# Two-layer modulated trunk: gated depthwise convolution, then bidirectional state-space block

A Trainium2 kernel in Tile, and a series of changes to it. Each change is traced through the code, then its result is given.

The kernel keeps the residual stream as eight [128, 640] tiles in pool `gp` and runs two layers over it, each gated by modulation vectors that `ada_block` computes. Dense products run on TensorE as three float32r matmuls over high and low halves that `split_w`, `modulate` and the output stages produce. Layer 0 in pool `l0` is a gated 31-tap depthwise convolution with layer norm; layer 1 in pool `l1` is a bidirectional chunked state-space block over four groups, written as the generators `phase_x`, `phase_bc`, `phase_z`, `phase_b` and `out2`. The PSUM pool `l1ps` has three tags: `mm` with two double-bank slots, `b` with three banks and `tr` with one. Dependencies between tiles order the engines, and each tag hands its slots out in code order as earlier tiles are released.

## The inputs

The reference program's inputs, by name, type and shape:

~~~text
x_prompt: float32 [1, 128, 1024]
x_sample: float32 [1, 512, 1024]
state_fwd: float32 [1, 1, 32, 64, 128]
state_bwd: float32 [1, 1, 32, 64, 128]
c: float32 [1, 1024]
c_ctx: float32 [1024]
ada_w: float32 [2, 1024, 3072]
ada_b: float32 [2, 3072]
norm_g: float32 [2, 1024]
conv_w_in: float32 [1, 1024, 6144]
conv_b_in: float32 [1, 6144]
conv_w_dw: float32 [1, 31, 2048]
conv_b_dw: float32 [1, 2048]
conv_ln_g: float32 [1, 2048]
conv_ln_b: float32 [1, 2048]
conv_w_out: float32 [1, 2048, 1024]
ssd_w_in: float32 [1, 1024, 5184]
ssd_w_conv: float32 [1, 5, 3072]
ssd_b_conv: float32 [1, 3072]
ssd_dt_bias_f: float32 [1, 32]
ssd_dt_bias_b: float32 [1, 32]
ssd_a_log_f: float32 [1, 32]
ssd_a_log_b: float32 [1, 32]
ssd_d: float32 [1, 32]
ssd_norm_g: float32 [1, 2048]
ssd_w_out: float32 [1, 2048, 1024]
final_norm_g: float32 [1024]
~~~

## The kernel

This version passes the check below.

~~~python
from contextlib import ExitStack
import concourse.bass as bass
import concourse.tile as tile
from concourse import mybir
from concourse._compat import with_exitstack
F32 = mybir.dt.float32
F32R = mybir.dt.float32r
I32 = mybir.dt.int32
AF = mybir.ActivationFunctionType
ALU = mybir.AluOpType
P = 128
NT = 640
NP = 128
HN = 320
KD = 8
EPS = 1e-6
CK = 31
NH = 32
NG = 4
PW = 642
_C = {}
_n = 0
for _name, _w in (
    ("ng0", 8), ("ng1", 8), ("fg", 8), ("b_in", 48), ("w_dw", 16 * CK), ("b_dw", 16),
    ("ln_g", 16), ("ln_b", 16), ("ada_b", 48), ("cond", 16), ("w_c", 24 * 5), ("b_c", 24),
    ("sn_g", 16), ("dtb", 1), ("alog", 1), ("sel", 2), ("eye", 128), ("d", 32),
):
    _C[_name] = (_n, _n + _w)
    _n += _w
NCST = _n
@with_exitstack
def trunk(ctx: ExitStack, tc: tile.TileContext, a: dict):
    nc = tc.nc
    PSUM = bass.MemoryType.PSUM
    gp = ctx.enter_context(tc.tile_pool(name="gp", bufs=1))
    dr = ctx.enter_context(tc.tile_pool(name="dr", bufs=1, space=bass.MemoryType.DRAM))
    V, S, G, T = nc.vector, nc.scalar, nc.gpsimd, nc.tensor
    cst = gp.tile([P, NCST], F32, name="cst")
    nc.sync.dma_start(out=cst, in_=a["cst"])
    def c(name, i=0, n=1):
        o = _C[name][0] + i
        return cst[:, o : o + n]
    eye = c("eye", 0, 128)
    ones = gp.tile([P, P], F32, name="ones")
    V.memset(ones, 1.0)
    epsb = gp.tile([P, 1], F32, name="epsb")
    V.memset(epsb, EPS)
    x = []
    for k in range(KD):
        t = gp.tile([P, NT], F32, name=f"x{k}")
        nc.sync.dma_start(out=t, in_=a["x"][:, k, :])
        x.append(t)
    def split_w(src, n, sub, pool=gp, bufs=(2, 3, 3)):
        wf = pool.tile([P, 1024], F32, tag="wf", bufs=bufs[0], name="wf")
        nc.sync.dma_start(out=wf[:, :n], in_=src)
        wh = pool.tile([P, 1024], F32R, tag="wh", bufs=bufs[1], name="wh")
        S.copy(out=wh[:, :n], in_=wf[:, :n])
        wl = pool.tile([P, 1024], F32R, tag="wl", bufs=bufs[2], name="wl")
        sub.tensor_sub(out=wl[:, :n], in0=wf[:, :n], in1=wh[:, :n].bitcast(F32))
        return wh, wl
    sc32 = gp.tile([P, KD, 2], F32, name="sc32")
    S.activation(out=sc32, in_=c("cond", 0, 16).rearrange("p (k c) -> p k c", c=2), func=AF.Silu)
    scr = gp.tile([P, KD, 4], F32R, name="scr")
    S.copy(out=scr[:, :, 0:2], in_=sc32)
    V.tensor_sub(out=scr[:, :, 2:4], in0=sc32, in1=scr[:, :, 0:2].bitcast(F32))
    mod = [gp.tile([P, 24, 2], F32, name=f"mod{l}") for l in range(2)]
    def ada_block(l, q, ptile, sub, **kw):
        ps = ptile("ada_ps")
        for kh in range(2):
            wh, wl = split_w(a["w_ada"][l, q, kh], 1024, sub, **kw)
            for k4 in range(4):
                k = kh * 4 + k4
                T.matmul(ps[0:4, 0:256], lhsT=scr[:, k, :], rhs=wh[:, k4 * 256 : k4 * 256 + 256], start=k == 0, stop=False)
                T.matmul(ps[0:4, 0:256], lhsT=scr[:, k, :], rhs=wl[:, k4 * 256 : k4 * 256 + 256], start=False, stop=k == 7)
        row = gp.tile([4, 256], F32, tag="ada_row", bufs=1, name="ada_row")
        V.tensor_copy(out=row, in_=ps[0:4, 0:256])
        ps2 = ptile("ada_ps2")
        for j in range(2):
            T.matmul(ps2[:, 2 * j : 2 * j + 2], lhsT=row[:, j * 128 : j * 128 + 128], rhs=c("sel", 0, 2)[0:4, :], start=True, stop=True)
        for j in range(2):
            V.tensor_scalar(out=mod[l][:, 2 * q + j, :], in0=ps2[:, 2 * j : 2 * j + 2], scalar1=c("ada_b", 24 * l + 2 * q + j), scalar2=None, op0=ALU.add)
    gsc = [gp.tile([P, KD, 2], F32, name=f"gsc{l}") for l in range(2)]
    def ada_scale(l, k):
        V.tensor_scalar(out=gsc[l][:, k, :], in0=mod[l][:, 8 + k, :], scalar1=1.0, scalar2=c(f"ng{l}", k), op0=ALU.add, op1=ALU.mult)
    def dense(ps, wh, wl, wcol, hi, lo, k, first, last):
        ws, wls = wh[:, wcol : wcol + 128], wl[:, wcol : wcol + 128]
        for n, (w, h) in enumerate(((ws, hi), (ws, lo), (wls, hi))):
            for b in range(2):
                T.matmul(ps[:, b, 0:HN], lhsT=w, rhs=h[:, b * HN : b * HN + HN], start=first and n == 0, stop=last and n == 2)
    EVEN = ((0, HN, 0), (HN, NT, 0))
    ODD = ((0, 384, 0), (384, NT, 128))
    def dense_all(ps, wh, wl, tiles, wofs, banks=EVEN):
        nk = len(tiles)
        for b, (t0, t1, at) in enumerate(banks):
            for k, (hi, lo) in enumerate(tiles):
                ws, wls = wh[:, wofs[k] : wofs[k] + 128], wl[:, wofs[k] : wofs[k] + 128]
                for n, (w, t) in enumerate(((ws, hi), (ws, lo), (wls, hi))):
                    T.matmul(ps[:, b, at : at + t1 - t0], lhsT=w, rhs=t[:, t0:t1], start=k == 0 and n == 0, stop=k == nk - 1 and n == 2)
    SEGS = ((0, slice(0, 64)), (1, slice(64, HN)))
    def halves(t):
        return t.rearrange("p (b n) -> p b n", b=2)
    def gated_residual(l, m, ps):
        for cd, sl in SEGS:
            xv = halves(x[m])[:, :, sl]
            V.scalar_tensor_tensor(out=xv, in0=ps[:, :, sl], scalar=mod[l][:, 16 + m, cd : cd + 1], in1=xv, op0=ALU.mult, op1=ALU.add)
    def rms_rstd(tiles, ptile, ttile):
        acc = ttile("rms_acc")
        S.activation(out=acc, in_=tiles[0], func=AF.Square)
        for k in range(1, KD):
            sq = ttile("rms_sq")
            S.activation(out=sq, in_=tiles[k], func=AF.Square)
            V.tensor_add(out=acc, in0=acc, in1=sq)
        rs = ttile("rms_rs")
        for b in range(2):
            ps = ptile("rms_ps")
            T.matmul(ps[:, 0:HN], lhsT=ones, rhs=acc[:, b * HN : b * HN + HN], start=True, stop=True)
            S.activation(out=rs[:, b * HN : b * HN + HN], in_=ps[:, 0:HN], func=AF.Sqrt, scale=1.0 / 1024, bias=epsb)
            V.reciprocal(out=rs[:, b * HN : b * HN + HN], in_=rs[:, b * HN : b * HN + HN])
        return rs
    def hbuf(name, dt=F32R):
        return gp.tile([P, NT], dt, tag="hT", bufs=16, name=name)
    def modulate(l, k, rs, ttile):
        t = ttile("modt")
        V.tensor_mul(out=t, in0=x[k], in1=rs)
        o = ttile("modo") if l else t
        for cd, sl in SEGS:
            tv = halves(t)[:, :, sl]
            ov = tv if l == 0 else halves(o[:, 0:NP] if cd == 0 else o[:, NP:NT])
            V.tensor_scalar(out=ov, in0=tv, scalar1=gsc[l][:, k, cd : cd + 1], scalar2=mod[l][:, k, cd : cd + 1], op0=ALU.mult, op1=ALU.add)
        hi, lo = hbuf("h_hi"), hbuf("h_lo")
        S.copy(out=hi, in_=o)
        V.tensor_sub(out=lo, in0=o, in1=hi.bitcast(F32))
        return hi, lo
    first = {}
    h = []
    pa_ctx = ExitStack()
    pp = pa_ctx.enter_context(tc.tile_pool(name="l0ps", bufs=1, space=PSUM))
    def pada(name):
        return pp.tile([P, 2, 512], F32, tag="mm", bufs=2, name=name)[:, 0, :]
    def mm(name):
        return pp.tile([P, 2, 512], F32, tag="mm", bufs=2, name=name)
    with tc.tile_pool(name="sp", bufs=1) as sp, tc.tile_pool(name="sps", bufs=1, space=PSUM) as sps:
        def pst(name):
            return sps.tile([P, 512], F32, tag="ada", bufs=4, name=name)
        def stt(name):
            return sp.tile([P, NT], F32, tag="st", bufs=6, name=name)
        rs0 = rms_rstd(x, pst, stt)
        first = [(g, mm(f"u{g}_")) for g in (16, 0)]
        wfirst = []
        for q in range(4):
            kw = dict(pool=sp, bufs=(4, 3, 3))
            ada_block(0, 4 + q, pst, V, **kw)
            ada_block(0, q, pst, V, **kw)
            if q == 0:
                wfirst = [split_w(a["w_in1"][g], 1024, G) for g, _ in first]
            for k in (2 * q, 2 * q + 1):
                ada_scale(0, k)
                h.append(modulate(0, k, rs0, stt))
                for (g, ps), (wh, wl) in zip(first, wfirst):
                    dense(ps, wh, wl, k * 128, *h[k], k, k == 0, k == 7)
    cvp = pa_ctx.enter_context(tc.tile_pool(name="cvps", bufs=1, space=PSUM))
    with tc.tile_pool(name="l0", bufs=1) as lp:
        def cs(name, dt=F32):
            return lp.tile([P, NT], dt, tag="cs", bufs=32, name=name)
        s1 = lp.tile([P, NT], F32, name="s1")
        s2 = lp.tile([P, NT], F32, name="s2")
        def in_tile(mt):
            ps = mm(f"u{mt}_")
            wh, wl = split_w(a["w_in1"][mt], 1024, G)
            dense_all(ps, wh, wl, h, [k * 128 for k in range(KD)])
            return ps
        cv = [None] * 16
        eb = []
        for i in range(4):
            t = lp.tile([P, 2, 30], F32, name=f"eb{i}")
            G.memset(t, 0.0)
            eb.append(t)
        def gate(i, psg, psa):
            sg = lp.tile([P, NT], F32, tag="tm", bufs=2, name="sg")
            S.activation(out=halves(sg), in_=psg[:, :, 0:HN], func=AF.Sigmoid, bias=c("b_in", 16 + i))
            v = lp.tile([P, NT], F32, tag="v", bufs=4, name="v")
            V.scalar_tensor_tensor(out=halves(v), in0=psa[:, :, 0:HN], scalar=c("b_in", i), in1=halves(sg), op0=ALU.add, op1=ALU.mult)
            return i, v
        def w_dw(i, tap):
            return c("w_dw", i * CK + tap)
        def rows(t):
            return t.rearrange("p (r w) -> p r w", w=64)
        def conv(items, npool):
            order = sorted((t for t in range(CK) if t != 15), key=lambda t: -abs(t - 15))
            late, taps = order[:npool], order[npool:]
            accs = [cvp.tile([P, 1024], F32, tag="cva", bufs=2, name="cva")[:, 0:NT] for _ in items]
            for (i, v), acc in zip(items, accs):
                S.activation(out=acc, in_=v, func=AF.Identity, scale=w_dw(i, 15), bias=c("b_dw", i))
            for tap in taps:
                d = tap - 15
                lo, hi = max(0, -d), min(64, 64 - d)
                for (i, v), acc in zip(items, accs):
                    V.scalar_tensor_tensor(out=rows(acc)[:, :, lo:hi], in0=rows(v)[:, :, lo + d : hi + d], scalar=w_dw(i, tap), in1=rows(acc)[:, :, lo:hi], op0=ALU.mult, op1=ALU.add)
            for (i, v), acc in zip(items, accs):
                out = cv[i]
                e = eb[i % 4]
                S.copy(out=e[:, 0, 14:29], in_=v[:, HN : HN + 15])
                S.copy(out=e[:, 1, 0:15], in_=v[:, 49:64])
                ea = e[:, :, :]
                win = bass.AP(tensor=ea.tensor, offset=ea.offset, ap=[list(ea.ap[0]), [30, 2], [1, 15], [1, 15]])
                wa = w_dw(i, 16)
                wv = bass.AP(tensor=wa.tensor, offset=wa.offset, ap=[list(wa.ap[0]), [-16, 2], [1, 15], [0, 15]])
                pr = lp.tile([P, 2, 15, 15], F32, tag="pr", bufs=1, name="seam")
                G.tensor_tensor(out=pr, in0=win, in1=wv, op=ALU.mult)
                for a0, a1, n in ((0, 8, 7), (0, 4, 4), (0, 2, 2), (0, 1, 1)):
                    G.tensor_add(out=pr[:, :, a0 : a0 + n, :], in0=pr[:, :, a0 : a0 + n, :], in1=pr[:, :, a1 : a1 + n, :])
                tps = []
                for tap in late:
                    d = tap - 15
                    lo, hi = max(0, -d), min(64, 64 - d)
                    tp = lp.tile([P, 10, 51], F32, tag="tp", bufs=3, name="tp")
                    S.activation(out=tp[:, :, 0 : hi - lo], in_=rows(v)[:, :, lo + d : hi + d], func=AF.Copy, scale=w_dw(i, tap))
                    tps.append((tp, lo, hi))
                S.copy(out=out, in_=acc)
                for tp, lo, hi in tps:
                    G.tensor_add(out=rows(out)[:, :, lo:hi], in0=rows(out)[:, :, lo:hi], in1=tp[:, :, 0 : hi - lo])
                oa = out[:, 49:64]
                seam = bass.AP(tensor=oa.tensor, offset=oa.offset, ap=[list(oa.ap[0]), [HN - 49, 2], [1, 15]])
                G.tensor_add(out=seam, in0=seam, in1=pr[:, :, 0, :])
        def ln_sums(i):
            out = cv[i]
            if i == 0:
                G.tensor_copy(out=s1, in_=out)
                S.activation(out=s2, in_=out, func=AF.Square)
            else:
                G.tensor_add(out=s1, in0=s1, in1=out)
                sq = lp.tile([P, NT], F32, tag="tm", bufs=2, name="sq")
                S.activation(out=sq, in_=out, func=AF.Square)
                G.tensor_add(out=s2, in0=s2, in1=sq)
        sz = [None] * 16
        def gated(i):
            if i == 0:
                psg, psa = first[0][1], first[1][1]
            else:
                psg, psa = in_tile(16 + i), in_tile(i)
            return gate(i, psg, psa)
        items = [gated(0), gated(1)]
        for i in range(16):
            if i < 14:
                items.append(gated(i + 2))
            cv[i] = cs(f"cv{i}")
            conv([items[i]], 4 if i < 14 else 0)
            if i % 2:
                for j in (i - 1, i):
                    ps = in_tile(32 + j)
                    sz[j] = cs(f"sz{j}")
                    S.activation(out=halves(sz[j]), in_=ps[:, :, 0:HN], func=AF.Silu, bias=c("b_in", 32 + j))
            ln_sums(i)
            if i % 4 == 3:
                ada_block(0, 8 + i // 4, pada, G)
        for q in range(8):
            ada_block(1, q, pada, V)
        for k in range(KD):
            ada_scale(1, k)
        mu = lp.tile([P, NT], F32, tag="tm", bufs=2, name="mu")
        rl = lp.tile([P, NT], F32, tag="tm", bufs=2, name="rl")
        for b in range(2):
            sl = slice(b * HN, b * HN + HN)
            p1 = pada("p1")
            T.matmul(p1[:, 0:HN], lhsT=ones, rhs=s1[:, sl], start=True, stop=True)
            p2 = pada("p2")
            T.matmul(p2[:, 0:HN], lhsT=ones, rhs=s2[:, sl], start=True, stop=True)
            S.mul(out=mu[:, sl], in_=p1[:, 0:HN], mul=1.0 / 2048)
            V.tensor_mul(out=rl[:, sl], in0=mu[:, sl], in1=mu[:, sl])
            V.scalar_tensor_tensor(out=rl[:, sl], in0=p2[:, 0:HN], scalar=1.0 / 2048, in1=rl[:, sl], op0=ALU.mult, op1=ALU.subtract)
            V.tensor_scalar(out=rl[:, sl], in0=rl[:, sl], scalar1=0.0, scalar2=None, op0=ALU.max)
            S.activation(out=rl[:, sl], in_=rl[:, sl], func=AF.Sqrt, bias=epsb)
            V.reciprocal(out=rl[:, sl], in_=rl[:, sl])
        yh, yl = [], []
        for i in range(16):
            t = cv[i]
            V.tensor_sub(out=t, in0=t, in1=mu)
            V.tensor_mul(out=t, in0=t, in1=rl)
            S.activation(out=t, in_=t, func=AF.Silu, scale=c("ln_g", i), bias=c("ln_b", i))
            G.tensor_mul(out=sz[i], in0=sz[i], in1=t)
            hi = hbuf("y_hi")
            S.copy(out=hi, in_=sz[i])
            lo = cs("y_lo", F32R)
            V.tensor_sub(out=lo, in0=sz[i], in1=hi.bitcast(F32))
            yh.append(hi)
            yl.append(lo)
        pa_ctx.close()
        po1 = pa_ctx.enter_context(tc.tile_pool(name="o1ps", bufs=1, space=PSUM))
        def mm(name):
            return po1.tile([P, 2, 512], F32, tag="mm", bufs=4, name=name)
        for pi, (m0, nm) in enumerate(((0, 3), (3, 3), (6, 2))):
            pss = [mm(f"o{m0 + j}_") for j in range(nm)]
            for kp in range(8):
                wh, wl = split_w(a[f"w_out1_{pi}"][kp], 2 * nm * 128, G)
                for k2 in range(2):
                    k = 2 * kp + k2
                    for j in range(nm):
                        dense(pss[j], wh, wl, (k2 * nm + j) * 128, yh[k], yl[k], k, k == 0, k == 15)
            for j in range(nm):
                m = m0 + j
                gated_residual(0, m, pss[j])
    pa_ctx.close()
    with tc.tile_pool(name="l1", bufs=1) as lp, tc.tile_pool(name="l1ps", bufs=1, space=PSUM) as pp:
        def pm(name):
            return pp.tile([P, 512], F32, tag="b", bufs=3, name=name)
        def mm(name):
            return pp.tile([P, 2, 512], F32, tag="mm", bufs=2, name=name)
        def t2k(name):
            return lp.tile([P, 656], F32, tag="t2k", bufs=3, name=name)
        def tnt(name):
            return t2k(name)[:, 0:NT]
        rs1 = rms_rstd(x, pm, tnt)
        h = [modulate(1, k, rs1, tnt) for k in range(KD)]
        if "dbg_x1" in a:
            for k in range(KD):
                nc.sync.dma_start(out=a["dbg_x1"][:, k, :], in_=x[k])
        def in_tile(name, src):
            ps = mm(name)
            wh, wl = split_w(src, 1024, V)
            dense_all(ps, wh, wl, h, [k * 128 for k in range(KD)], ODD)
            return ps
        for q in range(8, 12):
            ada_block(1, q, pm, V)
        msk = lp.tile([P, P], I32, name="msk")
        nc.sync.dma_start(out=msk, in_=a["msk"])
        R = slice(0, 64)
        colt = [lp.tile([P, 5, P], F32, name=f"cols{n}") for n in (1, 2)]
        cols1, cols2 = ([t[:, ch, :] for ch in range(5)] for t in colt)
        decb = lp.tile([P, 64, 5], F32, name="decb")
        acd = dr.tile([64, NT], F32, name="acd")
        decd = dr.tile([64, 5], F32, name="decd")
        if True:
            pdt = in_tile("dt", a["w_dt"])
            def tr(name):
                if name in ("xr", "rp", "e", "q"):
                    return lp.tile([P, NT], F32, tag="yhl", bufs=4, name=name)
                return lp.tile([P, NT], F32, tag="gf", bufs=5, name=name)
            xr, rp, e, q, t, u = (tr(n) for n in ("xr", "rp", "e", "q", "t", "u"))
            xr, rp, e, q, t, u = (z[R, :] for z in (xr, rp, e, q, t, u))
            S.activation(out=xr[:, 0:NP], in_=pdt[R, 0, 0:NP], func=AF.Identity, bias=c("dtb")[R, :])
            S.activation(out=halves(xr[:, NP:NT]), in_=pdt[R, :, 128:384], func=AF.Identity, bias=c("dtb")[R, :])
            V.tensor_scalar(out=rp, in0=xr, scalar1=0.0, scalar2=None, op0=ALU.max)
            V.scalar_tensor_tensor(out=e, in0=xr, scalar=-1.0, in1=xr, op0=ALU.mult, op1=ALU.min)
            S.activation(out=e, in_=e, func=AF.Exp)
            V.tensor_scalar(out=q, in0=e, scalar1=2.0, scalar2=None, op0=ALU.add)
            V.reciprocal(out=q, in_=q)
            V.tensor_mul(out=t, in0=e, in1=q)
            V.tensor_mul(out=t, in0=t, in1=t)
            V.tensor_scalar(out=u, in0=t, scalar1=1.0 / 17, scalar2=None, op0=ALU.mult)
            for n in (15, 13, 11, 9, 7, 5, 3):
                V.scalar_tensor_tensor(out=u, in0=u, scalar=1.0 / n, in1=t, op0=ALU.add, op1=ALU.mult)
            V.tensor_scalar(out=u, in0=u, scalar1=1.0, scalar2=2.0, op0=ALU.add, op1=ALU.mult)
            V.tensor_mul(out=q, in0=q, in1=u)
            V.tensor_mul(out=e, in0=e, in1=q)
            V.tensor_add(out=e, in0=e, in1=rp)
            S.activation(out=u, in_=rp, func=AF.Exp, scale=-1.0)
            V.tensor_mul(out=u, in0=u, in1=q)
            V.tensor_add(out=u, in0=u, in1=rp)
            S.activation(out=u, in_=u, func=AF.Ln)
            V.scalar_tensor_tensor(out=u, in0=xr, scalar=0.0, in1=u, op0=ALU.min, op1=ALU.add)
            an = lp.tile([P, 1], F32, name="an")
            S.activation(out=an[R, :], in_=c("alog")[R, :], func=AF.Exp)
            V.tensor_scalar(out=q, in0=e, scalar1=an[R, :], scalar2=-1.0, op0=ALU.mult, op1=ALU.mult)
            V.memset(t, 1.0)
            t5 = t.rearrange("p (c l) -> p c l", l=128)
            V.memset(t5[0:32, :, 0:1], 0.0)
            V.memset(t5[32:64, :, 127:128], 0.0)
            ac = rp
            V.tensor_tensor_scan(out=ac[0:32, :], data0=t[0:32, :], data1=q[0:32, :], initial=0.0, op0=ALU.mult, op1=ALU.add)
            V.tensor_tensor_scan(out=ac[32:64, ::-1], data0=t[32:64, ::-1], data1=q[32:64, ::-1], initial=0.0, op0=ALU.mult, op1=ALU.add)
            nc.sync.dma_start(out=acd, in_=ac)
            stk1 = tr("stk1")
            stk2 = tr("stk2")
            V.tensor_sub(out=stk1[0:64, :], in0=ac, in1=u)
            ea = xr
            S.activation(out=ea, in_=ac, func=AF.Exp)
            V.tensor_copy(out=stk1[64:128, :], in_=ea)
            a5 = ac.rearrange("p (c l) -> p c l", l=128)
            w5 = t.rearrange("p (c l) -> p c l", l=128)
            V.tensor_sub(out=w5[0:32], in0=a5[0:32, :, 127:128].broadcast_to([32, 5, 128]), in1=a5[0:32])
            V.tensor_sub(out=w5[32:64], in0=a5[32:64, :, 0:1].broadcast_to([32, 5, 128]), in1=a5[32:64])
            S.activation(out=t, in_=t, func=AF.Exp)
            V.tensor_mul(out=stk2[0:64, :], in0=t, in1=e)
            V.tensor_copy(out=stk2[64:128, :], in_=e)
            e5 = ea.rearrange("p (c l) -> p c l", l=128)
            de = lp.tile([P, 5], F32, name="de")
            V.tensor_copy(out=de[0:32, :], in_=e5[0:32, :, 127])
            V.tensor_copy(out=de[32:64, :], in_=e5[32:64, :, 0])
            nc.sync.dma_start(out=decd, in_=de[0:64, :])
            nc.sync.dma_start(out=decb, in_=decd.unsqueeze(0).broadcast_to([P, 64, 5]))
            for stk, cols in ((stk1, colt[0]), (stk2, colt[1])):
                for c0, c1 in ((1, 5), (0, 1)):
                    pt = pp.tile([P, 512], F32, tag="tr", bufs=1, name="pt")
                    for ch in range(c0, c1):
                        T.transpose(pt[:, (ch - c0) * 128 : (ch - c0) * 128 + 128], stk[:, ch * 128 : ch * 128 + 128], eye)
                    S.copy(out=cols[:, c0:c1, :], in_=pt[:, 0 : (c1 - c0) * 128].rearrange("p (c n) -> p c n", n=128))
        up = []
        for i in range(2):
            t = lp.tile([P, 646], F32, name=f"up{i}")
            G.memset(t[:, 0:2], 0.0)
            G.memset(t[:, 130:132], 0.0)
            G.memset(t[:, 644:646], 0.0)
            up.append(t)
        nup = [0]
        def xbc(name, j, tag, bufs):
            ps = in_tile(name, a["w_xbc"][j])
            u = up[nup[0] % 2]
            nup[0] += 1
            S.copy(out=u[:, 2:130], in_=ps[:, 0, 0:NP])
            S.copy(out=halves(u[:, 132:644]), in_=ps[:, :, 128:384])
            acc = t2k("cacc")[:, 0:PW]
            S.activation(out=acc, in_=u[:, 0:PW], func=AF.Identity, scale=c("w_c", j * 5), bias=c("b_c", j))
            for d in range(1, 5):
                V.scalar_tensor_tensor(out=acc, in0=u[:, d : d + PW], scalar=c("w_c", j * 5 + d), in1=acc, op0=ALU.mult, op1=ALU.add)
            o = lp.tile([P, PW], F32, tag=tag, bufs=bufs, name=name)
            S.activation(out=o, in_=acc, func=AF.Silu)
            return o
        def cofs(ch):
            return 0 if ch == 0 else 2 + ch * 128
        D8 = lambda ap: ap.rearrange("p (h q) -> p h q", h=8)
        def bc64(cols, o):
            return cols[:, o : o + 8].unsqueeze(2).broadcast_to([P, 8, 64])
        grp = {}
        def to_tokens(src, dst):
            for c0, c1 in ((1, 5), (0, 1)):
                pt = pp.tile([P, 512], F32, tag="tr", bufs=1, name="ptx")
                for ch in range(c0, c1):
                    T.transpose(pt[:, (ch - c0) * 128 : (ch - c0) * 128 + 128], src[:, cofs(ch) : cofs(ch) + 128], eye)
                S.copy(out=dst[:, c0:c1, :], in_=pt[:, 0 : (c1 - c0) * 128].rearrange("p (c n) -> p c n", n=128))
        def phase_x(g):
            xt = lp.tile([P, 5, 512], F32, tag="xt", bufs=2, name="xt")
            grp[g] = dict(xt=[xt[:, ch, :] for ch in range(5)])
            for j in range(4):
                xs = xbc("xs", 4 * g + j, "xs", 1)
                to_tokens(xs, xt[:, :, j * 128 : j * 128 + 128])
                yield
        def phase_bc(g):
            B = xbc("B", 16 + g, "bc", 2)
            Bt = lp.tile([P, 5, 128], F32, tag="Bt", bufs=1, name="Bt")
            to_tokens(B, Bt)
            yield
            C = xbc("C", 20 + g, "bc", 2)
            grp[g].update(B=B, Bt=Bt, C=C)
            yield
        last_tr = {}
        def phase_z(g):
            hold = ExitStack()
            zt = lp.tile([P, 5, 512], F32, tag="zs", bufs=1, name="zs")
            zs = grp[g]["zs"] = [zt[:, ch, :] for ch in range(5)]
            for hf in range(2):
                ws = [split_w(a["w_z"][2 * g + hf, kh], 1024, V) for kh in range(2)]
                for ch in range(5):
                    ps = pm("pz")
                    if g and ch == 0 and hf == 0:
                        hold.enter_context(tc.issue_after(last_tr[g - 1].ins))
                    for k in range(KD):
                        wh, wl = ws[k // 4]
                        o = (k % 4) * 256
                        for n, (st, mv) in enumerate(((h[k][0], wh), (h[k][0], wl), (h[k][1], wh))):
                            T.matmul(ps[:, 0:256], lhsT=st[:, ch * 128 : ch * 128 + 128], rhs=mv[:, o : o + 256], start=k == 0 and n == 0, stop=k == 7 and n == 2)
                    hold.close()
                    S.activation(out=zs[ch][:, hf * 256 : hf * 256 + 256], in_=ps[:, 0:256], func=AF.Silu)
                    if ch % 2:
                        yield
                yield
        def phase_b(g):
            xt, B, Bt, C = (grp[g][n] for n in ("xt", "B", "Bt", "C"))
            o8 = 8 * g
            sf, sb = {}, {}
            for st, key, c0 in ((sf, "st_f", 1), (sb, "st_b", 4)):
                st[c0] = lp.tile([P, 512], F32, tag="st", bufs=7, name=f"{key}{c0}")
                nc.sync.dma_start(out=st[c0], in_=a[key][g])
            def chunk_state(ch, back):
                xw = lp.tile([P, 512], F32, tag="xw", bufs=2, name="xw")
                G.tensor_mul(out=D8(xw), in0=D8(xt[ch]), in1=bc64(cols2[ch], 32 * back + o8))
                ps = pp.tile([P, 512], F32, tag="b", bufs=3, name="pst")
                T.matmul(ps, lhsT=Bt[:, ch, :], rhs=xw, start=True, stop=True)
                return ps
            def chain(step, back):
                st = sb if back else sf
                ch = 4 - step if back else 1 + step
                nx = ch - 1 if back else ch + 1
                ps = chunk_state(ch, back)
                st[nx] = lp.tile([P, 512], F32, tag="st", bufs=7, name="stn")
                dec = decb[:, 32 * back + o8 : 32 * back + o8 + 8, ch].unsqueeze(2).broadcast_to([P, 8, 64])
                G.tensor_mul(out=D8(st[nx]), in0=D8(st[ch]), in1=dec)
                V.tensor_add(out=st[nx], in0=st[nx], in1=ps)
            def final_prompt(back):
                ps = chunk_state(0, back)
                o = lp.tile([P, 512], F32, tag="st", bufs=7, name="stp")
                S.copy(out=o, in_=ps)
                nc.sync.dma_start(out=a["o_st"][back, g], in_=o)
            ssq = lp.tile([P, 5], F32, tag="ssq", bufs=2, name="ssq")
            def chunk_y(ch):
                l0 = cofs(ch)
                gfs = []
                for hq in range(2):
                    gf = lp.tile([P, 4, 128], F32, tag="gf", bufs=5, name="gf")
                    gb = lp.tile([P, 4, 128], F32, tag="gf", bufs=5, name="gb")
                    for gt, o in ((gf, o8 + 4 * hq), (gb, 32 + o8 + 4 * hq)):
                        nc.sync.dma_start(out=gt, in_=acd[o : o + 4, ch * 128 : ch * 128 + 128].unsqueeze(0).broadcast_to([P, 4, 128]))
                        G.tensor_sub(out=gt, in0=gt, in1=cols1[ch][:, o : o + 4].unsqueeze(2).broadcast_to([P, 4, 128]))
                    V.copy_predicated(out=gf, mask=msk.unsqueeze(1).broadcast_to([P, 4, 128]), data=gb)
                    S.activation(out=gf, in_=gf, func=AF.Exp)
                    gfs.append(gf)
                pcb = pp.tile([P, 512], F32, tag="b", bufs=3, name="pcb")
                T.matmul(pcb[:, 0:128], lhsT=B[:, l0 : l0 + 128], rhs=C[:, l0 : l0 + 128], start=True, stop=True)
                for gf in gfs:
                    V.tensor_mul(out=gf, in0=gf, in1=pcb[:, 0:128].unsqueeze(1).broadcast_to([P, 4, 128]))
                cbd = lp.tile([P, 1], F32, tag="cbd", bufs=2, name="cbd")
                junk = lp.tile([P, 128], F32, tag="junk", bufs=1, name="junk")
                V.scalar_tensor_tensor(out=junk, in0=pcb[:, 0:128], scalar=1.0, in1=eye, op0=ALU.mult, op1=ALU.mult, accum_out=cbd)
                co = lp.tile([P, 8], F32, tag="co", bufs=2, name="co")
                V.scalar_tensor_tensor(out=co, in0=cols2[ch][:, 96 + o8 : 104 + o8], scalar=cbd, in1=c("d", o8, 8), op0=ALU.mult, op1=ALU.add)
                y = lp.tile([P, 512], F32, tag="y", bufs=2, name="y")
                G.tensor_mul(out=D8(y), in0=D8(xt[ch]), in1=co.unsqueeze(2).broadcast_to([P, 8, 64]))
                py = pp.tile([P, 512], F32, tag="b", bufs=3, name="py")
                for hh in range(8):
                    T.matmul(py[:, hh * 64 : hh * 64 + 64], lhsT=gfs[hh // 4][:, hh % 4, :], rhs=xt[ch][:, hh * 64 : hh * 64 + 64], start=True, stop=True)
                V.tensor_add(out=y, in0=y, in1=py)
                if ch:
                    for st, o in ((sf, 64 + o8), (sb, 96 + o8)):
                        po = pp.tile([P, 512], F32, tag="b", bufs=3, name="po")
                        T.matmul(po, lhsT=C[:, l0 : l0 + 128], rhs=st[ch], start=True, stop=True)
                        yo = lp.tile([P, 512], F32, tag="yo", bufs=2, name="yo")
                        V.tensor_mul(out=D8(yo), in0=D8(po), in1=bc64(cols1[ch], o))
                        G.tensor_add(out=y, in0=y, in1=yo)
                zs = grp[g]["zs"]
                V.tensor_mul(out=zs[ch], in0=zs[ch], in1=y)
                sq = lp.tile([P, 512], F32, tag="yo", bufs=2, name="ysq")
                S.activation(out=sq, in_=zs[ch], func=AF.Square, accum_out=ssq[:, ch : ch + 1])
            for s in range(3):
                chain(s, 0)
                yield
            for back in range(2):
                final_prompt(back)
            yield
            for s, ch in enumerate((4, 3, 2, 1, 0)):
                if s < 3:
                    chain(s, 1)
                chunk_y(ch)
                yield
            zs = grp[g]["zs"]
            S.activation(out=ssq, in_=ssq, func=AF.Sqrt, scale=1.0 / 512, bias=epsb)
            V.reciprocal(out=ssq, in_=ssq)
            for ch in range(5):
                S.activation(out=zs[ch], in_=zs[ch], func=AF.Copy, scale=ssq[:, ch : ch + 1])
            yh, yl = [], []
            grp[g].update(yh=yh, yl=yl)
            for j in range(4):
                gj = c("sn_g", 4 * g + j)
                if g < 3:
                    hi = lp.tile([P, NT], F32R, tag="yhl", bufs=4, name="yh")
                    lo = lp.tile([P, NT], F32R, tag="yhl", bufs=4, name="yl")
                else:
                    hi, lo = hbuf("yh"), hbuf("yl")
                for c0, c1, sl in ((1, 5, slice(64, HN)), (0, 1, slice(0, 64))):
                    pt = pp.tile([P, 512], F32, tag="tr", bufs=1, name="pty")
                    for ch in range(c0, c1):
                        last_tr[g] = T.transpose(pt[:, (ch - c0) * 128 : (ch - c0) * 128 + 128], zs[ch][:, j * 128 : j * 128 + 128], eye)
                    pv = halves(pt[:, 0 : (c1 - c0) * 128])
                    ho, lw = halves(hi)[:, :, sl], halves(lo)[:, :, sl]
                    S.activation(out=ho, in_=pv, func=AF.Copy, scale=gj)
                    V.scalar_tensor_tensor(out=lw, in0=pv, scalar=gj, in1=ho.bitcast(F32), op0=ALU.mult, op1=ALU.subtract)
                yh.append(hi)
                yl.append(lo)
                yield
        def out2(g):
            yh, yl = grp[g]["yh"], grp[g]["yl"]
            for hf in range(2):
                tiles = [(yh[2 * hf + k], yl[2 * hf + k]) for k in range(2)]
                for mq in range(2):
                    wh, wl = split_w(a["w_out2"][g, hf, mq], 1024, V)
                    for j in range(4):
                        m = 4 * mq + j
                        ps = mm("o2")
                        dense_all(ps, wh, wl, tiles, [k * 512 + j * 128 for k in range(2)])
                        gated_residual(1, m, ps)
                        if j % 2:
                            yield
        AHEAD = 300
        def rest(*gens):
            for g in gens:
                for _ in g:
                    pass
        rest(phase_x(0))
        for g in range(NG):
            rest(phase_bc(g))
            if g:
                rest(out2(g - 1))
            rest(phase_z(g))
            with tc.high_priority(offset=AHEAD):
                rest(phase_b(g))
            if g < 3:
                rest(phase_x(g + 1))
        rest(out2(3))
        rs2 = rms_rstd(x, pm, tnt)
        for k in range(KD):
            o = t2k("fo")[:, 0:NT]
            V.scalar_tensor_tensor(out=o, in0=x[k], scalar=c("fg", k), in1=rs2, op0=ALU.mult, op1=ALU.mult)
            nc.sync.dma_start(out=a["o_y"][:, k, :], in_=o)
def layout(inp):
    import numpy as np
    f = {k: np.asarray(v) for k, v in inp.items()}
    con = np.ascontiguousarray
    z = {}
    xa = np.concatenate([f["x_prompt"].reshape(2, 64, 1024), f["x_sample"].reshape(2, 256, 1024)], axis=1)
    z["x"] = con(xa.reshape(NT, KD, P).transpose(2, 1, 0))
    z["w_ada"] = con(f["ada_w"].reshape(2, 2, 4, P, 12, 256).transpose(0, 4, 1, 3, 2, 5)).reshape(2, 12, 2, P, 1024)
    z["w_in1"] = con(f["conv_w_in"][0].reshape(KD, P, 48, 128).transpose(2, 1, 0, 3)).reshape(48, P, 1024)
    wo = f["conv_w_out"][0].reshape(8, 2, P, 1024)
    for i, (m0, nm) in enumerate(((0, 3), (3, 3), (6, 2))):
        z[f"w_out1_{i}"] = con(wo[:, :, :, m0 * 128 : (m0 + nm) * 128].transpose(0, 2, 1, 3)).reshape(8, P, 2 * nm * 128)
    wi = f["ssd_w_in"][0]
    z["w_xbc"] = con(wi[:, 2048:5120].reshape(KD, P, 24, 128).transpose(2, 1, 0, 3)).reshape(24, P, 1024)
    z["w_z"] = con(wi[:, 0:2048].reshape(2, 4, P, 8, 256).transpose(3, 0, 2, 1, 4)).reshape(8, 2, P, 1024)
    wd = np.zeros((KD, P, 128), np.float32)
    wd[:, :, 0:64] = wi[:, 5120:5184].reshape(KD, P, 64)
    z["w_dt"] = con(wd.transpose(1, 0, 2)).reshape(P, 1024)
    z["w_out2"] = con(f["ssd_w_out"][0].reshape(4, 2, 2, P, 2, 512).transpose(0, 1, 4, 3, 2, 5)).reshape(4, 2, 2, P, 1024)
    for k, n in (("st_f", "state_fwd"), ("st_b", "state_bwd")):
        z[k] = con(f[n][0, 0].reshape(NG, 8, 64, 128).transpose(0, 3, 1, 2)).reshape(NG, P, 512)
    cs = np.zeros((P, NCST), np.float32)
    def put(name, arr):
        lo, hi = _C[name]
        cs[: arr.shape[0], lo:hi] = arr
    def cols(v):
        return v.reshape(-1, P).T
    put("ng0", cols(f["norm_g"][0]))
    put("ng1", cols(f["norm_g"][1]))
    put("fg", cols(f["final_norm_g"]))
    put("b_in", cols(f["conv_b_in"][0]))
    put("w_dw", f["conv_w_dw"][0].reshape(CK, 16, P).transpose(2, 1, 0).reshape(P, 16 * CK))
    put("b_dw", cols(f["conv_b_dw"][0]))
    put("ln_g", cols(f["conv_ln_g"][0]))
    put("ln_b", cols(f["conv_ln_b"][0]))
    put("ada_b", f["ada_b"].reshape(48, P).T)
    put("cond", np.stack([f["c_ctx"].reshape(KD, P).T, f["c"][0].reshape(KD, P).T], axis=-1).reshape(P, 16))
    put("w_c", f["ssd_w_conv"][0].reshape(5, 24, P).transpose(2, 1, 0).reshape(P, 120))
    put("b_c", cols(f["ssd_b_conv"][0]))
    put("sn_g", cols(f["ssd_norm_g"][0]))
    put("dtb", np.concatenate([f["ssd_dt_bias_f"][0], f["ssd_dt_bias_b"][0]])[:, None])
    put("alog", np.concatenate([f["ssd_a_log_f"][0], f["ssd_a_log_b"][0]])[:, None])
    sel = np.zeros((4, 2), np.float32)
    sel[0, 0] = sel[1, 1] = sel[2, 0] = sel[3, 1] = 1.0
    put("sel", sel)
    put("eye", np.eye(P, dtype=np.float32))
    put("d", np.broadcast_to(f["ssd_d"][0][None, :], (P, NH)))
    z["cst"] = cs
    z["msk"] = np.tril(np.ones((P, P), np.int32), -1)
    return z
OUTS = {"o_y": (P, KD, NT), "o_st": (2, NG, P, 512)}
def unlayout(o_y, o_st):
    import numpy as np
    y = np.ascontiguousarray(o_y.transpose(2, 1, 0)).reshape(2, HN, 1024)
    st = np.ascontiguousarray(o_st.reshape(2, NG, P, 8, 64).transpose(0, 1, 3, 4, 2)).reshape(2, 1, 1, NH, 64, 128)
    return (
        np.ascontiguousarray(y[:, :64]).reshape(1, NP, 1024),
        np.ascontiguousarray(y[:, 64:]).reshape(1, NT - NP, 1024),
        st[0],
        st[1],
    )
def kernel(**inputs):
    import concourse.bacc as bacc
    from concourse.bass_utils import run_bass_kernel_spmd
    nc = bacc.Bacc("TRN2", target_bir_lowering=False, num_devices=1)
    arrays = layout(inputs)
    aps = {}
    for n, v in arrays.items():
        aps[n] = nc.dram_tensor(n, v.shape, mybir.dt.from_np(v.dtype), kind="ExternalInput").ap()
    for n, s in OUTS.items():
        aps[n] = nc.dram_tensor(n, s, F32, kind="ExternalOutput").ap()
    with tile.TileContext(nc, schedule_with_timeline_sim=True) as tc:
        trunk(tc, aps)
    r = run_bass_kernel_spmd(nc, [arrays], core_ids=[0])
    return unlayout(*(r.results[0][n] for n in OUTS))
~~~

## The check

Each version is built for the chip and then run in the instruction-level simulator with its race detector on. The run must end, and the outputs must be finite and agree with the reference within bounds. A version can fail by a data race (a PSUM bank conflict among them), a semaphore race, a deadlock, NaN or inf, wrong values, a read of memory that it has not written, or a refusal by the build. The simulator fills memory that was never written with NaN and refuses most reads of bytes that still belong to an earlier tile. Tile gives a tile its slot at its first write; tiles of one tag take their slots in the order in which the code first writes them, while other ready work may be reordered; a deadlock over slots is found when the kernel is built.

## Change 1, to the kernel above

~~~diff
--- before.py
+++ after.py
@@ -578,21 +578,34 @@
                         gated_residual(1, m, ps)
                         if j % 2:
                             yield
-        AHEAD = 300
         def rest(*gens):
             for g in gens:
                 for _ in g:
                     pass
+        def weave(b, nb, *fill):
+            fill = [f for f in fill if f is not None]
+            steps = [f for f in fill for _ in range(LEN[f.__name__])]
+            done = 0
+            for n, f in enumerate(steps):
+                while done < nb and done * len(steps) <= n * nb:
+                    with tc.high_priority(offset=AHEAD):
+                        next(b, None)
+                    done += 1
+                next(f, None)
+            while done < nb:
+                with tc.high_priority(offset=AHEAD):
+                    next(b, None)
+                done += 1
+            rest(*fill)
+        LEN = dict(phase_x=4, phase_z=6, out2=8)
+        AHEAD = 300
         rest(phase_x(0))
         for g in range(NG):
             rest(phase_bc(g))
-            if g:
-                rest(out2(g - 1))
-            rest(phase_z(g))
-            with tc.high_priority(offset=AHEAD):
-                rest(phase_b(g))
-            if g < 3:
-                rest(phase_x(g + 1))
+            b = phase_b(g)
+            weave(b, 4, out2(g - 1) if g else None, phase_z(g))
+            weave(b, 5, phase_x(g + 1) if g < 3 else None)
+            rest(b)
         rest(out2(3))
         rs2 = rms_rstd(x, pm, tnt)
         for k in range(KD):
~~~

The change replaces the back-to-back calls of `out2`, `phase_z`, `phase_b` and `phase_x` with a `weave` helper that alternates steps of `phase_b` with steps of the others. Two things are to be checked: whether every `zs` tile that `chunk_y` reads is filled by `phase_z` earlier in the code, and whether tiles of `yhl`, `tr` and `b` can all get slots in the new order.

`phase_b` yields after each of three `chain(s, 0)` calls and once after the two `final_prompt` calls. Those four steps read `xt`, `Bt`, `cols2`, `decb` and the states; `chunk_y` starts in the fifth. The first `weave` has `nb` 4 and ends in `rest(*fill)`, which exhausts `phase_z(g)`: two `hf` by five `ch`. All of `zs` is therefore written in the code before the second `weave` reaches `chunk_y`.

`yhl` has 4 slots and one group writes 8 tiles, so `yh` of `j` 2 waits for `out2(g)` with `hf` 0, while its `pty` holds the one `tr` slot. Next in the code, `phase_bc(g + 1)` puts B and C into `bc`, frees both `mm` slots, and needs `tr` for `Bt`. The first `pst` waits for `Bt`, and `pz` queues behind it in `b`.

`out2(g)` needs weights, `mm` and the tiles of `j` 0 and 1, none of them held back by these waits. It frees four `yhl` slots; `tr`, `Bt`, `pst` and `pz` follow, so no wait closes a circle.

Verdict: it passes the check.

Result: the version passed the check.

## Change 2, to the kernel above

~~~diff
--- before.py
+++ after.py
@@ -412,9 +412,8 @@
             S.activation(out=acc, in_=u[:, 0:PW], func=AF.Identity, scale=c("w_c", j * 5), bias=c("b_c", j))
             for d in range(1, 5):
                 V.scalar_tensor_tensor(out=acc, in0=u[:, d : d + PW], scalar=c("w_c", j * 5 + d), in1=acc, op0=ALU.mult, op1=ALU.add)
-            o = lp.tile([P, PW], F32, tag=tag, bufs=bufs, name=name)
-            S.activation(out=o, in_=acc, func=AF.Silu)
-            return o
+            S.activation(out=acc, in_=acc, func=AF.Silu)
+            return acc
         def cofs(ch):
             return 0 if ch == 0 else 2 + ch * 128
         D8 = lambda ap: ap.rearrange("p (h q) -> p h q", h=8)
@@ -431,7 +430,7 @@
             xt = lp.tile([P, 5, 512], F32, tag="xt", bufs=2, name="xt")
             grp[g] = dict(xt=[xt[:, ch, :] for ch in range(5)])
             for j in range(4):
-                xs = xbc("xs", 4 * g + j, "xs", 1)
+                xs = xbc("xs", 4 * g + j, "xs", 3)
                 to_tokens(xs, xt[:, :, j * 128 : j * 128 + 128])
                 yield
         def phase_bc(g):
~~~

The change makes `xbc` apply Silu in place and return its `t2k` accumulator, so the `xs` and `bc` tiles are no longer allocated. Two things are to be checked: whether three `t2k` slots suffice while `B`, `C` and the `xs` results stay live, and whether `out2` can still get an `mm` slot to release `yhl` tiles when `xbc` accumulators wait for `t2k`.

`t2k` has 3 slots. `B` and `C` of group g keep two from `phase_bc(g)` until `chunk_y`, which takes tiles of `b`, `gf`, `y` and other tags but none of `t2k`. The third slot serves the first `xs` of `phase_x(g + 1)`. The next ones wait for `to_tokens` or `chunk_y` to free a slot, and `chunk_y` waits for none of them. The Silu reads and writes the same elements of `acc`. Three slots suffice.

After `chunk_y`, `pty` of `j` 2 holds the one `tr` slot until `out2(g)` with `hf` 0 frees `yhl`. Meanwhile the accumulators of `xs` 0, 1 and 2 fill `t2k`. `xs` 3 is copied into `up[1]` and B into `up[0]`, which frees their `mm` slots. C cannot overwrite `up[1]` while `xs` 3 waits, so it keeps one of the 2 `mm` slots.

The other slot goes to the `o2` tiles in turn, each released by `gated_residual`. All eight `o2` tiles of `hf` 0 run, `yhl` is freed, and `tr`, `t2k` and `up[1]` follow.

Verdict: it passes the check.

Result: the version passed the check.

## Change 3, to the kernel above

~~~diff
--- before.py
+++ after.py
@@ -550,12 +550,12 @@
             for j in range(4):
                 gj = c("sn_g", 4 * g + j)
                 if g < 3:
-                    hi = lp.tile([P, NT], F32R, tag="yhl", bufs=4, name="yh")
-                    lo = lp.tile([P, NT], F32R, tag="yhl", bufs=4, name="yl")
+                    hi = lp.tile([P, NT], F32R, tag="yhl", bufs=8, name="yh")
+                    lo = lp.tile([P, NT], F32R, tag="yhl", bufs=8, name="yl")
                 else:
                     hi, lo = hbuf("yh"), hbuf("yl")
                 for c0, c1, sl in ((1, 5, slice(64, HN)), (0, 1, slice(0, 64))):
-                    pt = pp.tile([P, 512], F32, tag="tr", bufs=1, name="pty")
+                    pt = pp.tile([P, 512], F32, tag="b", bufs=3, name="pty")
                     for ch in range(c0, c1):
                         last_tr[g] = T.transpose(pt[:, (ch - c0) * 128 : (ch - c0) * 128 + 128], zs[ch][:, j * 128 : j * 128 + 128], eye)
                     pv = halves(pt[:, 0 : (c1 - c0) * 128])
~~~

The change declares `bufs=8` for the `yh` and `yl` tiles of tag `yhl`, which `tr` still declares with 4, and moves `pty` from PSUM tag `tr` to tag `b`. Two things are to be checked: whether `gp` and `l1` fit in SBUF with the resulting `yhl` slots, and whether `pty` and the other `b` tiles can each get a slot in code order.

The `tr` function runs before any group and takes `xr`, `rp`, `e` and `q` from `lp` with `tag="yhl", bufs=4`. `phase_b(0)` reaches `j` 0 with `g < 3` and asks the same pool for `yh` with `tag="yhl", bufs=8`. One tag is one shared set of slots with one size. 8 contradicts the 4 already recorded, so the request in the `hi` line is refused while the code is traced.

A second fault lies behind it. The Trainium skill ("SBUF — State Buffer") gives about 208 KiB usable per partition; `gp` takes 100,512 bytes and leaves about 112,300. With eight `yhl` slots of 2,560 bytes `l1` takes 121,696. That total needs every tag of the pool, so the refused request comes first.

`pty` is asked for only after `hi` and `lo`, so its move to `b` is never reached. Each `pty` has two kinds of reader, `S.activation` and `V.scalar_tensor_tensor`, and the `b` tiles before it are read by earlier code. The build stops at `yh`.

Verdict: the build refuses it.

Result: the version was refused by the build.

~~~text
AssertionError: In a pool, same tags must have the same bufs, align_bytes and offset, but bufs 8 != 4 or align_bytes 32 != 32 or offset None != None for yhl
  line 674, in kernel: trunk(tc, aps)
  line 593, in trunk: rest(phase_b(g))
  line 584, in rest: for _ in g:
  line 553, in phase_b: hi = lp.tile([P, NT], F32R, tag="yhl", bufs=8, name="yh")
~~~

## Change 4, on top of change 1

~~~diff
--- before.py
+++ after.py
@@ -487,7 +487,7 @@
                 V.tensor_add(out=st[nx], in0=st[nx], in1=ps)
             def final_prompt(back):
                 ps = chunk_state(0, back)
-                o = lp.tile([P, 512], F32, tag="st", bufs=7, name="stp")
+                o = lp.tile([P, 512], F32, tag="st", bufs=6, name="stp")
                 S.copy(out=o, in_=ps)
                 nc.sync.dma_start(out=a["o_st"][back, g], in_=o)
             ssq = lp.tile([P, 5], F32, tag="ssq", bufs=2, name="ssq")
@@ -550,8 +550,8 @@
             for j in range(4):
                 gj = c("sn_g", 4 * g + j)
                 if g < 3:
-                    hi = lp.tile([P, NT], F32R, tag="yhl", bufs=4, name="yh")
-                    lo = lp.tile([P, NT], F32R, tag="yhl", bufs=4, name="yl")
+                    hi = lp.tile([P, NT], F32R, tag="yhl", bufs=8, name="yh")
+                    lo = lp.tile([P, NT], F32R, tag="yhl", bufs=8, name="yl")
                 else:
                     hi, lo = hbuf("yh"), hbuf("yl")
                 for c0, c1, sl in ((1, 5, slice(64, HN)), (0, 1, slice(0, 64))):
~~~

The change declares `bufs=6` for `stp` in tag `st` and `bufs=8` for `yh` and `yl` in tag `yhl`, leaving the tags' other declarations at 7 and 4. Two things are to be checked: whether `gp` and `l1` together fit in SBUF with the resulting slots, and whether the live `st` tiles fit the count that the pool takes from mixed declarations.

`tr` declares tag `yhl` of `lp` with `bufs=4`; the changed `hi` and `lo` lines declare 8. At eight slots of 2,560 bytes, with `st` at seven, `l1` takes 121,696 bytes. The Trainium skill ("SBUF — State Buffer") gives about 208 KiB usable, of which `gp` with 100,512 bytes leaves about 112,300. This place holds two faults, mixed counts and an overfull pool. Both come late: `hi` and `lo` are asked for under `rest(b)`, after both `weave` calls, and the total needs every tag of the pool.

In group 0 the first `weave` steps `phase_b` four times. Step one takes the `st_f` and `st_b` loads and one `stn`, all with `bufs=7`; steps two and three take two more `stn` at 7. Step four calls `final_prompt(0)`, which asks for `stp` with `bufs=6`. Five states are live there, so six slots would hold them.

The number itself is the fault. A tag is one set of slots with one size, and no count follows from 7 and 6. The request for `stp` is refused inside the first `weave`.

Verdict: the build refuses it.

Result: the version was refused by the build.

~~~text
AssertionError: In a pool, same tags must have the same bufs, align_bytes and offset, but bufs 6 != 7 or align_bytes 32 != 32 or offset None != None for st
  line 606, in trunk: weave(b, 4, out2(g - 1) if g else None, phase_z(g))
  line 592, in weave: next(b, None)
  line 536, in phase_b: final_prompt(back)
  line 490, in final_prompt: o = lp.tile([P, 512], F32, tag="st", bufs=6, name="stp")
~~~

## Change 5, on top of change 2

~~~diff
--- before.py
+++ after.py
@@ -21,13 +21,16 @@
 _C = {}
 _n = 0
 for _name, _w in (
-    ("ng0", 8), ("ng1", 8), ("fg", 8), ("b_in", 48), ("w_dw", 16 * CK), ("b_dw", 16),
-    ("ln_g", 16), ("ln_b", 16), ("ada_b", 48), ("cond", 16), ("w_c", 24 * 5), ("b_c", 24),
+    ("ng0", 8), ("ng1", 8), ("fg", 8), ("ada_b", 48), ("cond", 16), ("w_c", 24 * 5), ("b_c", 24),
     ("sn_g", 16), ("dtb", 1), ("alog", 1), ("sel", 2), ("eye", 128), ("d", 32),
 ):
     _C[_name] = (_n, _n + _w)
     _n += _w
 NCST = _n
+for _name, _w in (("b_in", 48), ("w_dw", 16 * CK), ("b_dw", 16), ("ln_g", 16), ("ln_b", 16)):
+    _C[_name] = (_n, _n + _w)
+    _n += _w
+NCST0 = _n - NCST
 @with_exitstack
 def trunk(ctx: ExitStack, tc: tile.TileContext, a: dict):
     nc = tc.nc
@@ -36,9 +39,12 @@
     dr = ctx.enter_context(tc.tile_pool(name="dr", bufs=1, space=bass.MemoryType.DRAM))
     V, S, G, T = nc.vector, nc.scalar, nc.gpsimd, nc.tensor
     cst = gp.tile([P, NCST], F32, name="cst")
-    nc.sync.dma_start(out=cst, in_=a["cst"])
+    nc.sync.dma_start(out=cst, in_=a["cst"][:, 0:NCST])
+    cst0 = []
     def c(name, i=0, n=1):
         o = _C[name][0] + i
+        if o >= NCST:
+            return cst0[0][:, o - NCST : o - NCST + n]
         return cst[:, o : o + n]
     eye = c("eye", 0, 128)
     ones = gp.tile([P, P], F32, name="ones")
@@ -170,6 +176,8 @@
             dense_all(ps, wh, wl, h, [k * 128 for k in range(KD)])
             return ps
         cv = [None] * 16
+        cst0.append(lp.tile([P, NCST0], F32, name="cst0"))
+        nc.sync.dma_start(out=cst0[0], in_=a["cst"][:, NCST : NCST + NCST0])
         eb = []
         for i in range(4):
             t = lp.tile([P, 2, 30], F32, name=f"eb{i}")
@@ -306,7 +314,7 @@
         def mm(name):
             return pp.tile([P, 2, 512], F32, tag="mm", bufs=2, name=name)
         def t2k(name):
-            return lp.tile([P, 656], F32, tag="t2k", bufs=3, name=name)
+            return lp.tile([P, 656], F32, tag="xs", bufs=3, name=name)
         def tnt(name):
             return t2k(name)[:, 0:NT]
         rs1 = rms_rstd(x, pm, tnt)
@@ -332,9 +340,7 @@
         if True:
             pdt = in_tile("dt", a["w_dt"])
             def tr(name):
-                if name in ("xr", "rp", "e", "q"):
-                    return lp.tile([P, NT], F32, tag="yhl", bufs=4, name=name)
-                return lp.tile([P, NT], F32, tag="gf", bufs=5, name=name)
+                return lp.tile([P, NT], F32, tag="yhl", bufs=8, name=name)
             xr, rp, e, q, t, u = (tr(n) for n in ("xr", "rp", "e", "q", "t", "u"))
             xr, rp, e, q, t, u = (z[R, :] for z in (xr, rp, e, q, t, u))
             S.activation(out=xr[:, 0:NP], in_=pdt[R, 0, 0:NP], func=AF.Identity, bias=c("dtb")[R, :])
@@ -408,7 +414,7 @@
             nup[0] += 1
             S.copy(out=u[:, 2:130], in_=ps[:, 0, 0:NP])
             S.copy(out=halves(u[:, 132:644]), in_=ps[:, :, 128:384])
-            acc = t2k("cacc")[:, 0:PW]
+            acc = lp.tile([P, PW], F32, tag=tag, bufs=bufs, name=name)
             S.activation(out=acc, in_=u[:, 0:PW], func=AF.Identity, scale=c("w_c", j * 5), bias=c("b_c", j))
             for d in range(1, 5):
                 V.scalar_tensor_tensor(out=acc, in0=u[:, d : d + PW], scalar=c("w_c", j * 5 + d), in1=acc, op0=ALU.mult, op1=ALU.add)
@@ -449,7 +455,7 @@
             for hf in range(2):
                 ws = [split_w(a["w_z"][2 * g + hf, kh], 1024, V) for kh in range(2)]
                 for ch in range(5):
-                    ps = pm("pz")
+                    ps = mm("pz")[:, 0, :]
                     if g and ch == 0 and hf == 0:
                         hold.enter_context(tc.issue_after(last_tr[g - 1].ins))
                     for k in range(KD):
@@ -549,12 +555,12 @@
             for j in range(4):
                 gj = c("sn_g", 4 * g + j)
                 if g < 3:
-                    hi = lp.tile([P, NT], F32R, tag="yhl", bufs=4, name="yh")
-                    lo = lp.tile([P, NT], F32R, tag="yhl", bufs=4, name="yl")
+                    hi = lp.tile([P, NT], F32R, tag="yhl", bufs=8, name="yh")
+                    lo = lp.tile([P, NT], F32R, tag="yhl", bufs=8, name="yl")
                 else:
                     hi, lo = hbuf("yh"), hbuf("yl")
                 for c0, c1, sl in ((1, 5, slice(64, HN)), (0, 1, slice(0, 64))):
-                    pt = pp.tile([P, 512], F32, tag="tr", bufs=1, name="pty")
+                    pt = pp.tile([P, 512], F32, tag="b", bufs=3, name="pty")
                     for ch in range(c0, c1):
                         last_tr[g] = T.transpose(pt[:, (ch - c0) * 128 : (ch - c0) * 128 + 128], zs[ch][:, j * 128 : j * 128 + 128], eye)
                     pv = halves(pt[:, 0 : (c1 - c0) * 128])
@@ -577,7 +583,7 @@
                         gated_residual(1, m, ps)
                         if j % 2:
                             yield
-        AHEAD = 300
+        AHEAD = 1000
         def rest(*gens):
             for g in gens:
                 for _ in g:
@@ -619,7 +625,7 @@
     z["w_out2"] = con(f["ssd_w_out"][0].reshape(4, 2, 2, P, 2, 512).transpose(0, 1, 4, 3, 2, 5)).reshape(4, 2, 2, P, 1024)
     for k, n in (("st_f", "state_fwd"), ("st_b", "state_bwd")):
         z[k] = con(f[n][0, 0].reshape(NG, 8, 64, 128).transpose(0, 3, 1, 2)).reshape(NG, P, 512)
-    cs = np.zeros((P, NCST), np.float32)
+    cs = np.zeros((P, NCST + NCST0), np.float32)
     def put(name, arr):
         lo, hi = _C[name]
         cs[: arr.shape[0], lo:hi] = arr
~~~

The change splits `cst`, merges `t2k` into `xs`, restores `bc`, puts the `tr` function's tiles in an eight-slot `yhl`, moves `pz` to `mm` and `pty` to `b`, and raises `AHEAD`. Two things are to be checked: whether `gp` and `l1` together fit in SBUF, and whether tiles of `xs`, `mm` and `b` can always get slots in code order.

`cst` shrinks to 412 floats, 1,664 bytes padded to 32. With `x` 20,480, `hT` 40,960, `wf`, `wh` and `wl` 32,768 and small tiles 2,272, `gp` takes 98,144 bytes. The Trainium skill ("SBUF — State Buffer") gives about 208 KiB usable, so about 114,700 bytes remain once `l0` is closed.

`l1` needs `xt` 20,480, `yhl` 8 × 2,560 = 20,480, `st` 7 × 2,048 = 14,336, `gf` and `zs` 10,240 each, `xs` 7,872, `bc` and `up` 5,184 each, `colt` 5,120, `xw`, `y` and `yo` 12,288, `Bt` 2,560, `decb` 1,280 and small tiles 1,280. The sum is 116,544 bytes, about 1,800 more than remain, so the pool `l1` cannot be placed.

Eight `yhl` slots hold all of one group's `yh` and `yl`, so `pty` in `b` waits for no `out2` after that of the group before. The `xs` tiles of `phase_x` are freed by `to_tokens`, and `pz` in `mm` by an activation whose `zs` slot earlier transposes release. These waits point to earlier code and close no circle; the build fails on bytes.

Verdict: the build refuses it.

Result: the version was refused by the build.

~~~text
ValueError: Not enough space for pool "l1" with 113.8125 kb per partition, max_allocated=0 in MemoryType.SB. There was 112 kb per partition left
  Pool allocated at kernel.py:311
  line 679, in kernel: trunk(tc, aps)
~~~
